# A change to a kernel

A Trainium2 kernel in raw Bass. Each change is traced through the code before it is run; then its result is given, and at the end why.

## The inputs

From the reference program:

~~~python
D_MODEL = 1024
BATCH = 1
SEQ = 256
DEPTH = 2
MEM_LEN = 256
MLA_HEADS = 8
MLA_NOPE = 64
MLA_ROPE = 32
MLA_V = 64
Q_LORA = 384
KV_LORA = 256
ROPE_THETA = 10000.0
Q_BLOCK = 128
HG_HEADS = 4
HG_KDIM = 128
HG_VDIM = 128
HG_CHUNK = 64
MEM_HEADS = 4
MEM_HDIM = 128
D_FF = 2816
N_BRANCH = 3
NORM_EPS = 1e-6
MLA_QK = MLA_NOPE + MLA_ROPE
HG_K = HG_HEADS * HG_KDIM
HG_V = HG_HEADS * HG_VDIM
MEM_W = MEM_HEADS * MEM_HDIM
IN_SPLITS = (Q_LORA, KV_LORA, MLA_ROPE, HG_K, HG_K, HG_V, HG_V, MEM_W, N_BRANCH * D_MODEL)
D_IN = sum(IN_SPLITS)
CHUNK = 64
MIX_WIDTH = D_MODEL
RWKV_HEADS = 8
RWKV_HEAD_DIM = 64
RWKV_WIDTH = RWKV_HEADS * RWKV_HEAD_DIM
DECAY_LORA = 64
ICL_LORA = 64
GATE_LORA = 128
RWKV_IN = 3 * RWKV_WIDTH + DECAY_LORA + ICL_LORA + GATE_LORA
RET_HEADS = 4
RET_QK_DIM = 64
RET_V_DIM = 128
RET_QK_WIDTH = RET_HEADS * RET_QK_DIM
RET_V_WIDTH = RET_HEADS * RET_V_DIM
RET_IN = 2 * RET_QK_WIDTH + 2 * RET_V_WIDTH
PROJ_WIDTH = RWKV_IN + RET_IN
LN_X_EPS = 64e-5
def setup_inputs(seed=0):
    out = dict(first_inputs(seed))
    for name, value in second_inputs(seed + 1).items():
        if name != "x":
            out[name + "_2"] = value
    return out
def setup_inputs(seed=0):
    import zlib
    import numpy as np
    out = dict(_drawn_inputs(seed))
    spreads = {}
    factors = {'q_lat_norm': 8.0,
     'kv_lat_norm': 6.675,
     'hg_out_norm': 3.937,
     'mem_norm': 8.0,
     'ffn2_norm': 2.922,
     'k_k_2': 3.215,
     'ln_x_b_2': 8.0}
    for name, (base, spread) in spreads.items():
        noise = np.random.default_rng([zlib.crc32(name.encode()), seed]).standard_normal(out[name].shape)
        drawn = base * np.exp(spread * noise) if base else spread * noise
        out[name] = __import__('jax').numpy.asarray(drawn.astype(out[name].dtype))
    for name, factor in factors.items():
        out[name] = (out[name] * factor).astype(out[name].dtype)
    return out
~~~

## The kernel

This version passes the check below. Parts that the changes do not touch are left out, as marked.

~~~python
from contextlib import ExitStack
import concourse.bass as bass
import numpy as np
from concourse import mybir
F32 = mybir.dt.float32
F32R = mybir.dt.float32r
BF16 = mybir.dt.bfloat16
I32 = mybir.dt.int32
U8 = mybir.dt.uint8
ALU = mybir.AluOpType
ACT = mybir.ActivationFunctionType
AX = mybir.AxisListType.X
P = 128
T = 256
# ... lines 15 to 20 left out
EPS = 1e-6
# ... lines 22 to 24 left out
QK = NOPE + ROPE
Q_LORA, KV_LORA = 384, 256
HG_H, HG_W = 4, 512
MEM_H, MEM_D = 4, 128
RW_H, RW_N, RW_W = 8, 64, 512
CHUNK = 64
RET_H, RET_K, RET_V = 4, 64, 128
# ... lines 32 to 48 left out
    def after(self, eng, name, key=0):
# ... lines 50 to 118 left out
VEC1 = [("ffn1_norm", 8), ("mix_norm", 8), ("ffn2_norm", 8), ("q_lat_norm", 3), ("kv_lat_norm", 2),
        ("hg_lower_bounds", 4), ("hg_out_norm", 1), ("mem_norm", 8)]
# ... lines 121 to 131 left out
COL1, COL2 = columns(VEC1), columns(VEC2)
def program(nc, ins, out, plan, counted, const_at):
# ... lines 134 to 137 left out
    with ExitStack() as ctx:
        def sb(name, shape, dt=F32):
            return ctx.enter_context(nc.sbuf_tensor(name, shape, dt))
        sig = Signals(nc, ctx, plan, counted)
        sem, done, after = sig.sem, sig.done, sig.after
        raw = sb("raw", [P, SLOTS, UNIT])
        w_hi = sb("w_hi", [P, SLOTS, UNIT], F32R)
        w_lo = sb("w_lo", [P, SLOTS, UNIT], F32R)
        x = sb("x", [P, DC, T])
        x_hl = sb("x_hl", [P, DC, 2, T], F32R)
        x_hi, x_lo = x_hl[:, :, 0, :], x_hl[:, :, 1, :]
        rms = sb("rms", [P, T])
        rms_col = sb("rms_col", [P, TT])
        var = sb("var", [P, T])
        cst = sb("cst", [P, ins["constants"].shape[1]])
        mask_u8 = sb("mask_u8", [P, 8 * P + 12 * CHUNK], U8)
        vec = sb("vec", [P, DEPTH * (N1 + N2) + N2])
        cur = sb("cur", [P, N2])
# ... lines 156 to 162 stand in the diff
        base = (nc.sbuf_base + 31) // 32 * 32
        slots = (nc.sbuf_usable_end - base) // 4096
        arena = sb("arena", [P, slots * 1024 + (base - nc.sbuf_base) // 4])
        def at(name, slot, shape, dt=F32):
            return nc.alloc_sbuf_tensor_at(name, [shape[0], *shape[1:]], dt, offset=base + int(slot * 4096))
        ps = ctx.enter_context(nc.psum_tensor("ps", [P, 8, 512], F32))
        def C(name):
            o, n = const_at[name]
# ... lines 171 to 177 left out
        unit_used = sem("unit_used")
# ... lines 179 to 200 left out
        def split_hi(act, q, slot):
            act.wait_ge(raw_full[slot], q * 16 + 16)
            act.wait_ge(unit_used, q * 3 + slot + 1)
            nc.scalar.copy(w_hi[:, slot, :], raw[:, slot, :]).then_inc(hi_ready, 1)
        def split_lo(dve, q, slot):
            dve.wait_ge(hi_ready, q * 3 + slot + 1)
            nc.vector.tensor_tensor(w_lo[:, slot, :], raw[:, slot, :], w_hi[:, slot, :].bitcast(F32),
                                    ALU.subtract).then_inc(lo_ready, 1)
# ... lines 209 to 212 left out
        def mm3(out_ap, wh, wl, ah, al, first, last, moving_w=False):
            for n, (w, a) in enumerate(((wh, ah), (wh, al), (wl, ah))):
# ... lines 215 to 221 left out
        def tile3(slot, off, width):
            return w_hi[:, slot, off:off + width], w_lo[:, slot, off:off + width]
        sq = at("sq", 0, [P, DC // 2, 2, T])
        def x_hi_act(act, n, p, gain):
            act.wait_ge(x_new, n * 4 + p + 1)
            for c in (2 * p, 2 * p + 1):
                nc.scalar.activation(x_hi[:, c, :], x[:, c, :], ACT.Copy, scale=gain(c)).then_inc(xhi_ready, 1)
            nc.scalar.activation(sq[:, p, :, :], x[:, 2 * p:2 * p + 2, :], ACT.Square).then_inc(sq_ready, 1)
        def x_lo_dve(dve, n, p, gain):
            for c in (2 * p, 2 * p + 1):
                dve.wait_ge(xhi_ready, n * 8 + c + 1)
                nc.vector.scalar_tensor_tensor(out=x_lo[:, c, :], in0=x[:, c, :], scalar=gain(c),
                                               in1=x_hi[:, c, :].bitcast(F32), op0=ALU.mult,
                                               op1=ALU.subtract).then_inc(xg_ready, 1)
# ... lines 236 to 242 left out
        def norm_act(act, n, q):
# ... lines 244 to 246 left out
            nc.scalar.activation(var[:, :], var[:, :], ACT.Sqrt).then_inc(sqrt_ready, 1)
        def norm_dve(dve, n, q, bank=6):
            dve.wait_ge(stats_done, n + 1)
            nc.vector.tensor_scalar(var[:, :], ps[:, bank, 0:T], 1.0 / D, EPS, ALU.mult, ALU.add).then_inc(var_ready, 1)
# ... lines 251 to 253 left out
            nc.vector.reciprocal(rms[:, :], var[:, :]).then_inc(rms_ready, 1)
# ... lines 255 to 280 left out
        def ffn_act(act, q, f, n, gain, gain_at, extra):
# ... lines 282 to 284 left out
            def high(i, a=0):
                act.wait_ge(h_done, f * FP + i + 1)
                nc.scalar.copy(h_hi[a][:, :, :], hid[:, :, :]).then_inc(hh_done, 1)
            nc.scalar.preload_act_table_set("silu_and_others")
# ... lines 289 to 310 left out
        def ffn_dve(dve, q, f, n, gain, gain_src, gain_at, extra):
# ... lines 312 to 330 left out
            def low(i, a=0):
                dve.wait_ge(hh_done, f * FP + i + 1)
                nc.vector.tensor_tensor(h_lo[a][:, :, :], hid[:, :, :], h_hi[a][:, :, :].bitcast(F32),
                                        ALU.subtract).then_inc(hl_done, 1)
# ... lines 335 to 364 left out
            if gain_at is not None:
                nc.vector.tensor_copy(cur[:, 0:gain_src.shape[1]], gain_src).then_inc(cur_ready, 1)
# ... lines 367 to 459 left out
        def prologue_act(act):
# ... lines 461 to 465 left out
            nc.scalar.activation(var[:, :], var[:, :], ACT.Sqrt).then_inc(mem_sqrt, 1)
            act.wait_ge(lb_ready, 1)
            nc.scalar.activation(lb_tmp[:, 0:2, :], lb_tmp[:, 0:2, :], ACT.Exp).then_inc(lb_ln, 1)
            act.wait_ge(lb_ready, 2)
            nc.scalar.activation(lb_tmp[:, :, :], lb_tmp[:, :, :], ACT.Ln).then_inc(lb_ln, 1)
            act.wait_ge(ang_ready, 1)
            nc.scalar.activation(rope_sin[:, :], rope_sin[:, :], ACT.Sin)
            nc.scalar.activation(rope_cos[:, :], rope_cos[:, :], ACT.Sin).then_inc(rope_ready, 1)
        def prologue_dve(dve):
            count = [0]
            def step(ins_):
                ins_.then_inc(pro, 1)
                count[0] += 1
                dve.wait_ge(pro, count[0])
# ... lines 480 to 485 stand in the diff
            dve.wait_ge(turned_vec, 1)
            for n in range(3):
                step(nc.vector.tensor_copy(vec[:, VEC_AT[n]:VEC_AT[n] + ROWS[n]], ps[:, 4, n * P:n * P + ROWS[n]]))
            for p in range(DC // 2):
                dve.wait_ge(turned_mem, p + 1)
                nc.vector.tensor_copy(memn[:, 2 * p:2 * p + 2, :], pair(p)).then_inc(memt_ready, 1)
            dve.wait_ge(mem_sum, 1)
            nc.vector.tensor_scalar(var[:, :], ps[:, 5, 0:T], 1.0 / D, EPS, ALU.mult, ALU.add).then_inc(mem_var, 1)
            TS, TTo = nc.vector.tensor_scalar, nc.vector.tensor_tensor
            h0, h1 = (vec[:, l * N1 + COL1["hg_lower_bounds"]:][:, 0:HG_H] for l in range(DEPTH))
            p0, p1 = lb_tmp[:, 0, :], lb_tmp[:, 1, :]
            t2 = lb_tmp[:, 2, :]
            step(TTo(t2, h0, h1, ALU.max))
            step(TTo(p0, h0, t2, ALU.subtract))
            step(TTo(p1, h1, t2, ALU.subtract))
            dve.sem_inc(lb_ready, 1)
            dve.wait_ge(lb_ln, 1)
            step(TTo(t2, p0, p1, ALU.add))
            step(nc.vector.reciprocal(t2, t2))
            step(TTo(p0, p0, t2, ALU.mult))
            step(TTo(p1, p1, t2, ALU.mult))
            step(TTo(p1, p0, p1, ALU.add))
            for l, p in enumerate((p0, p1)):
                step(TTo(lb_small[:, l, :], p, p0, ALU.subtract))
            step(TS(lb_small[:, 6:8, :], lb_small[:, 0:2, :], -1.0, 1.0, ALU.mult, ALU.add))
            step(TS(lb_tmp[:, 0:2, :], lb_small[:, 0:2, :], 1e-19, None, ALU.max))
            step(TS(lb_tmp[:, 2:4, :], lb_small[:, 6:8, :], 1e-19, None, ALU.max))
            step(TS(lb_small[:, 2:4, :], lb_small[:, 0:2, :], 1e-19, -1e30, ALU.is_lt, ALU.mult))
            dve.sem_inc(lb_ready, 1)
            dve.wait_ge(lb_ln, 2)
            step(TTo(lb_small[:, 2:4, :], lb_small[:, 2:4, :], lb_tmp[:, 0:2, :], ALU.add))
            step(nc.vector.tensor_copy(lb_small[:, 4:6, :], lb_tmp[:, 2:4, :]))
            step(nc.vector.tensor_copy(ang[:, :], pos_i[:, :]))
            step(nc.vector.tensor_scalar(ang[:, :], ang[:, :], C("inv_freq"), None, ALU.mult))
            for dst, shift, quarter in ((rope_sin, 0.0, 0.0), (rope_cos, 0.25, np.pi / 2)):
                step(nc.vector.tensor_scalar(turns[:, :], ang[:, :], 1.0 / (2 * np.pi), shift, ALU.mult, ALU.add))
                step(nc.vector.tensor_scalar(turns[:, :], turns[:, :], 12582912.0, 12582912.0, ALU.add,
                                             ALU.subtract))
# ... lines 524 to 527 left out
                step(nc.vector.scalar_tensor_tensor(out=dst[:, :], in0=turns[:, :], scalar=-first, in1=ang[:, :],
                                                    op0=ALU.mult, op1=ALU.add))
                step(nc.vector.scalar_tensor_tensor(out=dst[:, :], in0=turns[:, :], scalar=-second, in1=dst[:, :],
                                                    op0=ALU.mult, op1=ALU.add))
                step(nc.vector.scalar_tensor_tensor(out=dst[:, :], in0=turns[:, :], scalar=-third, in1=dst[:, :],
                                                    op0=ALU.mult, op1=ALU.add))
                if quarter:
                    step(nc.vector.tensor_scalar(dst[:, :], dst[:, :], float(quarter), None, ALU.add))
                step(nc.vector.tensor_scalar(dst[:, :], dst[:, :], 3.1415925, -3.1415925, ALU.min, ALU.max))
            dve.sem_inc(ang_ready, 1)
            dve.wait_ge(mem_sqrt, 1)
            step(nc.vector.reciprocal(var[:, :], var[:, :]))
            for c in range(DC):
                step(nc.vector.tensor_tensor(memn[:, c, :], memn[:, c, :], var[:, :], ALU.mult))
            split_lo(dve, 0, 0)
            split_lo(dve, 0, 1)
        def signal(name):
            def one(ins_, key=None):
                if key is None:
                    key = ("step", sig.steps)
# ... lines 548 to 553 left out
        def V(ins_, key=None, then=False):
            own = vector_sig(ins_, key)
            if key is None or then:
                after(nc.vector, "vector_done", own)
        def A(ins_, key=None, then=False):
            own = scalar_sig(ins_, key)
            if key is None or then:
                after(nc.scalar, "scalar_done", own)
# ... lines 562 to 565 left out
        def need(eng, **keys):
            for name, key in keys.items():
                for k in (key if isinstance(key, list) else [key]):
                    after(eng, name + "_done", k)
        def uq_(q, j):
            return q + j // 3, j % 3
        def bank2(b):
            return ps[:, b:b + 2, :].rearrange("p b (a t) -> p (b a) t", a=2)
        def bank4(b):
            return ps[:, b:b + 4, :].rearrange("p b (a t) -> p (b a) t", a=2)
        U_MK, U_MV, U_C, U_HF, U_MQ, U_HQ, U_HI, U_UQ, U_OM, U_UKV, U_HG, U_OA, U_OH, U_OUT = (
            0, 2, 4, 7, 9, 11, 13, 17, 21, 23, 28, 32, 36, 38)
        U_GATE = {"m": (15, 16, 19, 20), "a": (24, 25, 26, 27), "h": (30, 31, 34, 35)}
        O_KR = Q_LORA + KV_LORA
# ... lines 580 to 582 left out
        O_GATE = O_MQ + MEM_H * MEM_D
# ... lines 584 to 587 left out
        mq_t = at("mq_t", 11, [P, MEM_H, T])
# ... lines 589 to 596 left out
        c_all_r = at("c_all_r", 0, [P, 2, T])
        kr = at("kr", 1.5, [P, T])
# ... lines 599 to 617 left out
        hg_gate = at("hg_gate", 10, [P, HG_H, T])
        o_hg = at("o_hg", 17, [P, HG_H, T])
        o_hg_sq = at("o_hg_sq", 18, [P, HG_H, T])
        o_hg_r = at("o_hg_r", 0, [P, HG_H, T])
        oh_hi = at("oh_hi", 13, [P, 4, T], F32R)
        oh_lo = at("oh_lo", 14, [P, 4, T], F32R)
        gates = {b: [at(f"gates_{b}{i}", slot, [P, 4, T]) for i, slot in enumerate(slots_)]
# ... lines 625 to 630 left out
        stat = sb("stat", [P, 32])
        idle = sb("idle", [P, 25])
        lb_cur = sb("lb_cur", [P, 3, HG_H])
        def mix1_sp(sp, l, n, q):
# ... lines 635 to 640 left out
            def gate(b, p):
                unit(U_GATE[b][p], from_w("w_in", D, O_GATE + "ahm".index(b) * D + p * 256, 256), DC, 256)
# ... lines 643 to 648 left out
            for u, c0 in ((U_HF, O_HF), (U_MQ, O_MQ), (U_HQ, O_HQ), (U_HI, O_HI)):
# ... lines 650 to 653 left out
            for h in range(2):
                unit(U_UQ + h, from_w("w_uq", Q_LORA, h * 384, 384), 3, 384)
# ... lines 656 to 661 left out
            sp.dma_start(raw[:, s, 1024:2048].rearrange("p (k n) -> p k n", k=2),
                         from_w("w_uv", KV_LORA, 0, 512)).then_inc(sem("uv_loaded"), 16)
            unit(U_UKV, from_w("w_uk", KV_LORA, 0, 512), 2, 512)
# ... lines 665 to 683 left out
        def mix1_pool(pool, l, n, q):
            need(pool, vector="g_cum")
            for lev, h in enumerate(LEVELS + (128,)):
# ... lines 687 to 692 left out
                G(nc.gpsimd.tensor_tensor(dl, mid, lo_, ALU.subtract))
# ... lines 694 to 696 left out
                else:
                    G(nc.gpsimd.tensor_tensor(du, up_, mid, ALU.subtract), ("d", lev))
# ... lines 699 to 705 left out
        def mem_hi():
            for c in range(DC):
                o = COL1["mem_norm"] + c
                A(nc.scalar.activation(mg_hi[:, c, :], memn[:, c, :], ACT.Copy, scale=cur[:, o:o + 1]), ("mg_hi", c))
        def mem_lo():
            for c in range(DC):
                need(nc.vector, scalar=("mg_hi", c))
                o = COL1["mem_norm"] + c
                V(nc.vector.scalar_tensor_tensor(out=mg_lo[:, c, :], in0=memn[:, c, :], scalar=cur[:, o:o + 1],
                                                 in1=mg_hi[:, c, :].bitcast(F32), op0=ALU.mult, op1=ALU.subtract),
                  ("mg_lo", c))
        def mix1_act(act, l, n, q):
            def split(j):
                split_hi(act, *uq_(q, j))
            def used(j):
                unit_done(act, *uq_(q, j))
            def exp_level(lev):
                need(act, pool=("d", lev))
                A(nc.scalar.activation(hg_d[:, :, :], hg_d[:, :, :], ACT.Exp), ("e", lev))
# ... lines 725 to 727 left out
            def softmax(s, src, heads, width, m_at, key):
                for h in range(heads):
                    A(nc.scalar.activation(s[:, h, 0:width], src(h), ACT.Exp, bias=stat[:, m_at + h:m_at + h + 1],
                                           accum_out=stat[:, m_at + 16 + h:m_at + 17 + h]), (key, h))
            def values(h):
                used(U_HI + h)
                for tt in range(TT):
                    A(nc.scalar.activation(hg_v[:, tt, h * 256:(h + 1) * 256], ps[:, 6 + h, tt * T:(tt + 1) * T],
                                           ACT.Copy, scale=rms_col[:, tt:tt + 1]), ("hg_v", h, tt))
            def merged_high(p):
                need(act, vector=("merged", "h", p))
                A(nc.scalar.copy(m_hi[:, 2 * p:2 * p + 2, :], gate_pair("m", p)), ("m_hi", p))
            exp_tables = "natural_log_exp_and_others"
            split(2)
            for h in range(2):
                used(U_MK + h)
                A(nc.scalar.copy(mem_k[:, 2 * h:2 * h + 2, :], pair(4 + h)), ("mem_k", h))
                split(3 + h)
            act.wait_ge(var_ready, n + 1)
            nc.scalar.activation(var[:, :], var[:, :], ACT.Sqrt).then_inc(sqrt_ready, 1)
            for h in range(2):
                used(U_MV + h)
                A(nc.scalar.copy(mem_v[:, :, h * 256:(h + 1) * 256],
                                 ps[:, 6 + h, :].rearrange("p (a n) -> p a n", a=2)), ("mem_v", h))
                split(5 + h)
            split(7)
            split(8)
            split(9)
            need(act, vector="c_all")
# ... lines 757 to 765 stand in the diff
            split(12)
            for c in range(5):
                need(act, vector=("c_norm", c))
                o = (COL1["q_lat_norm"] + c) if c < 3 else (COL1["kv_lat_norm"] + c - 3)
                A(nc.scalar.activation(c_hi[:, c, :], c_all[:, c, :], ACT.Copy, scale=cur[:, o:o + 1]), ("c_hi", c))
            need(act, vector="log_k")
            A(nc.scalar.activation(hg_k[:, :, :], hg_k[:, :, :], ACT.Exp), "hg_k_exp")
            split(13)
            need(act, vector="ab_diff")
            A(nc.scalar.activation(hg_d[:, :, :], hg_d[:, :, :], ACT.Abs))
            A(nc.scalar.activation(hg_d[:, :, :], hg_d[:, :, :], ACT.Exp, scale=-1.0))
            A(nc.scalar.activation(hg_d[:, :, :], hg_d[:, :, :], ACT.Ln, bias=1.0), "ln2")
# ... lines 778 to 788 left out
            nc.scalar.preload_act_table_set(exp_tables)
# ... lines 790 to 794 left out
            A(nc.scalar.copy(om_hi[:, :, :], bank2(0)), "om_hi")
            for h in range(2):
                used(U_UQ + h)
                for b in range(2):
                    o = 4 * h + 2 * b
                    A(nc.scalar.copy(q_t[0:QK, o:o + 2, :], pair((2, 0)[h] + b)[0:QK]), ("q_t", h, b))
                split(20 + h)
            nc.scalar.preload_act_table_set(exp_tables)
# ... lines 803 to 807 left out
            nc.scalar.preload_act_table_set(exp_tables)
# ... lines 809 to 815 left out
            for b in range(4):
                A(nc.scalar.copy(k_t[0:NOPE, 2 * b:2 * b + 2, :], pair(2 + b)[0:NOPE]), ("k_t", b))
            for tt in range(TT):
                A(nc.scalar.copy(v_mla[:, tt, :], ps[:, tt, :]), ("v_mla", tt))
# ... lines 820 to 833 left out
            for b in range(2):
                A(nc.scalar.copy(p_k0[:, 4 * b:4 * b + 4, P:T],
                                 ps[:, 2 + b, :].rearrange("p (h t) -> p h t", h=4)), ("p_k0", b))
            sigmoid("a", 1)
            split(32)
            need(act, tensor="o_mla")
            A(nc.scalar.copy(oa_hi[:, :, :], bank2(2)), "oa_hi")
            need(act, vector="hgate")
            A(nc.scalar.activation(hg_gate[:, :, :], hg_gate[:, :, :], ACT.Silu), "hg_gate")
# ... lines 843 to 865 stand in the diff
                x_hi_act(act, n + 1, p, gain_of(0, 2))
        def rms_n(k):
            return rms[:, :].unsqueeze(1).broadcast_to([P, k, T])
        col_tmp = at("col_tmp", 18, [P, TT, P])
        def rms_columns():
            V(nc.vector.tensor_tensor(col_tmp[:, :, :], rms[:, :].rearrange("p (a t) -> p a t", a=TT),
                                      ident.unsqueeze(1).broadcast_to([P, TT, P]), ALU.mult))
            V(nc.vector.tensor_reduce(rms_col[:, :], col_tmp[:, :, :], AX, ALU.add), "rms_col")
        def mix1_dve(dve, l, n, q):
            def split(j):
                split_lo(dve, *uq_(q, j))
            def used(j):
                unit_done(dve, *uq_(q, j))
            TTo, TS, STT = nc.vector.tensor_tensor, nc.vector.tensor_scalar, nc.vector.scalar_tensor_tensor
# ... lines 880 to 884 left out
            def neg(at_, heads, key):
                V(TS(stat[:, at_:at_ + heads], stat[:, at_:at_ + heads], -1.0, None, ALU.mult), key)
            def normalise(s, at_, heads, width, exp_key, key):
                need(dve, scalar=(exp_key, heads - 1))
                V(nc.vector.reciprocal(stat[:, at_:at_ + heads], stat[:, at_:at_ + heads]))
                V(TTo(s, s, stat[:, at_:at_ + heads].unsqueeze(2).broadcast_to([P, heads, width]), ALU.mult), key)
# ... lines 891 to 900 left out
            def gate(b, p, bank):
                used(U_GATE[b][p])
                V(TTo(gate_pair(b, p), pair(bank), rms_n(2), ALU.mult), ("gate", b, p))
            def merge(b, p, bank):
                if p % 2:
                    used({"m": U_OM, "a": U_OA, "h": U_OH}[b] + p // 2)
                else:
                    need(dve, tensor=("o", b, p))
                need(dve, scalar=("gate", b, p // 2))
                if b == "m":
                    V(TTo(gate_pair(b, p), pair(bank), gate_pair(b, p), ALU.mult), ("merged", b, p))
                else:
                    V(TTo(prod[:, :, :], pair(bank), gate_pair(b, p), ALU.mult))
                    V(TTo(gate_pair("m", p), gate_pair("m", p), prod[:, :, :], ALU.add), ("merged", b, p), True)
            def merged_low(p):
                need(dve, scalar=("m_hi", p))
                V(TTo(m_lo[:, 2 * p:2 * p + 2, :], gate_pair("m", p), m_hi[:, 2 * p:2 * p + 2, :].bitcast(F32),
                      ALU.subtract), ("m_lo", p))
# ... lines 919 to 921 left out
            TS(var[:, :], ps[:, 3, 0:T], 1.0 / D, EPS, ALU.mult, ALU.add).then_inc(var_ready, 1)
            split(4)
            dve.wait_ge(sqrt_ready, n + 1)
            nc.vector.reciprocal(rms[:, :], var[:, :]).then_inc(rms_ready, 1)
# ... lines 926 to 930 left out
            used(U_C + 2)
            V(TTo(c_all[:, 0:4, :], bank2(0), rms_n(4), ALU.mult))
            V(TTo(c_all[:, 4, :], ps[:, 2, 0:T], rms[:, :], ALU.mult))
            V(TTo(kr[0:QK, :], ps[0:QK, 2, T:2 * T], rms[0:QK, :], ALU.mult), "c_all")
            split(9)
            split(10)
            used(U_HF + 1)
            V(TTo(g_cum[:, :, :], bank2(4), rms_n(4), ALU.mult), "z", True)
            split(11)
            r = slice(NOPE, QK)
# ... lines 941 to 957 stand in the diff
                o = (COL1["q_lat_norm"] + c) if c < 3 else (COL1["kv_lat_norm"] + c - 3)
                V(STT(out=c_lo[:, c, :], in0=c_all[:, c, :], scalar=cur[:, o:o + 1],
                      in1=c_hi[:, c, :].bitcast(F32), op0=ALU.mult, op1=ALU.subtract), ("c_lo", c))
# ... lines 961 to 969 stand in the diff
            need(dve, scalar="ln2")
            V(TTo(hg_kq[:, :, :], hg_kq[:, :, :], hg_d[:, :, :], ALU.add))
            for h in range(HG_H):
                V(nc.vector.tensor_tensor_scan(g_cum[:, h, :], C("reset128"), hg_kq[:, h, :], 0.0, ALU.mult,
                                               ALU.add), "g_cum" if h == HG_H - 1 else ("g_cum", h))
            split(14)
            need(dve, tensor="s_mem")
# ... lines 977 to 980 left out
            used(U_HQ + 1)
            V(TTo(hg_q[:, :, :], bank2(4), rms_n(4), ALU.mult), "hq")
# ... lines 983 to 994 left out
            V(TTo(om_lo[:, :, :], bank2(0), om_hi[:, :, :].bitcast(F32), ALU.subtract), "om_lo")
# ... lines 996 to 1009 left out
            merge("m", 0, 4)
            merge("m", 1, 5)
            split(24)
            take_level(3)
            merge("m", 2, 0)
            merge("m", 3, 1)
            split(25)
            V(TTo(k_t[r, :, :], kr[r, :].unsqueeze(1).broadcast_to([ROPE, MLA_H, T]),
# ... lines 1018 to 1022 left out
            scale = QK ** -0.5
            causal8 = C("causal").unsqueeze(1).broadcast_to([P, MLA_H, P])
            need(dve, tensor="s_q0")
            V(STT(out=s_q0[:, :, :], in0=bank_heads(4, 2), scalar=scale, in1=causal8, op0=ALU.mult, op1=ALU.add),
# ... lines 1027 to 1030 left out
            V(STT(out=s_q1[:, :, P:T], in0=bank4(0)[:, :, P:T], scalar=scale, in1=causal8, op0=ALU.mult,
                  op1=ALU.add))
            V(TS(s_q1[:, :, 0:P], bank4(0)[:, :, 0:P], scale, None, ALU.mult), "s_q1", True)
# ... lines 1034 to 1049 left out
            need(dve, tensor="t_q1")
            V(nc.vector.tensor_copy(p_k1[:, :, :], bank_heads(4, 2)), "p_k1")
            used(U_HG + 1)
            V(TTo(hg_gate[:, :, :], bank2(0), rms_n(4), ALU.mult), "hgate")
            split(32)
            need(dve, tensor="o_hg")
            V(nc.vector.tensor_copy(o_hg[:, :, :], bank2(6)), "o_hg")
            need(dve, scalar="oa_hi")
# ... lines 1058 to 1097 stand in the diff
                                        ALU.add).then_inc(x_new, 1)
                x_lo_dve(dve, n + 1, h, gain_of(0, 2))
                if h < 3:
                    split(41 + h)
            sq_sum_dve(dve, n + 1)
        def project(pe, q, j, cols, rhs_hi, rhs_lo, k, width, outs, first_wait=None):
            q_, s = uq_(q, j)
            unit_split(pe, q_, s)
            started = set()
            for i in range(k):
                if first_wait:
                    first_wait(i)
                for off, o, bank in outs:
                    last = mm3(o, *tile3(s, i * width + off, P), rhs_hi[:, i, :], rhs_lo[:, i, :],
# ... lines 1112 to 1114 left out
        def project_rows(pe, q, j, a_hi, a_lo, k, base_, width, outs, signal_unit=True):
# ... lines 1116 to 1118 left out
            for i in range(k):
                wh, wl = tile3(s, base_ + i * width, width)
# ... lines 1121 to 1131 left out
        def mix1_pe(pe, l, n, q):
            def w_in(j, bank):
                project(pe, q, j, 256, x_hi, x_lo, DC, 256, cols2(bank))
            def gate(b, p, bank):
                w_in(U_GATE[b][p], bank)
# ... lines 1137 to 1187 left out
            tensor_sig(mm(ps[:, 0, 0:T], C("rot_mla")[0:QK, :], kr[0:QK, :]), "kr_rot")
            pe.wait_ge(rms_ready, n + 1)
            need(pe, scalar="c_sq")
            for c in range(5):
                last = mm(ps[:, 3, 0:T] if c < 3 else ps[:, 3, T:2 * T], C("ones"), c_sq[:, c, :], c == 0, c == 4)
            tensor_sig(last, "c_stats")
            need(pe, scalar=("mem_v", 1))
            w_in(U_MQ, 6)
# ... lines 1196 to 1202 stand in the diff
                    last = mm(ps[:, i // 2, (i % 2) * T:(i % 2 + 1) * T], mq_t[:, h, qt * P:(qt + 1) * P],
                              mem_k[:, h, :], i % 2 == 0, i % 2 == 1)
            tensor_sig(last, "s_mem")
            w_in(U_HQ + 1, 5)
            for h in range(2):
                project_rows(pe, q, U_HI + h, x_hi, x_lo, DC, 0, 256,
                             [(ps[:, 6 + h, 0:T], 0, h), (ps[:, 6 + h, T:2 * T], 1, h)])
            need(pe, vector="hq")
# ... lines 1211 to 1310 left out
            tensor_sig(last, "o_mla")
            need(pe, vector=("a", 7))
            for h in range(HG_H):
                o = ps[:, 6 + h // 2, (h % 2) * T:(h % 2 + 1) * T]
                v = lambda tt: hg_v[:, tt, h * P:(h + 1) * P]
                mm(o[:, 0:P], v(0), hg_a[:, 2 * h, :], h % 2 == 0, False)
                mm(o[:, P:T], v(0), hg_a128[:, h, :], False, False)
                last = mm(o[:, P:T], v(1), hg_a[:, 2 * h + 1, :], False, h % 2 == 1)
# ... lines 1319 to 1329 stand in the diff
            need(pe, vector=("gate", "h", 1))
            gate("h", 2, 0)
            gate("h", 3, 1)
            need(pe, vector=["oh_lo", ("merged", "a", 1)])
            branch("h", U_OH, 0, oh_hi, oh_lo, 4)
            need(pe, vector=("merged", "a", 3))
            branch("h", U_OH, 1, oh_hi, oh_lo, 2)
            need(pe, vector=("gate", "h", 3))
# ... lines 1338 to 1365 left out
        ret_s = [at(f"ret_s{a}", slot, [P, 2, 3, P]) for a, slot in enumerate((11, 16))]
# ... lines 1367 to 1369 left out
        o_ret_sq = at("o_ret_sq", 6, [P, RET_H, T])
# ... lines 1371 to 1388 left out
        state = sb("state", [P, 4, CHUNK])
# ... lines 1390 to 1395 left out
        def c2(name, c):
            o = COL2[name] + c
            return cur[:, o:o + 1]
# ... lines 1399 to 1439 left out
        def mix2_act(act, l, n, q):
            def split(j):
                split_hi(act, *uq_(q, j))
            def used(j):
                unit_done(act, *uq_(q, j))
            def shifted(pad, dst, mu, key):
                need(act, vector=key + "_pad")
                for c in range(4):
                    A(nc.scalar.activation(dst[:, c, :], pad[:, c, 1:T + 1], ACT.Copy,
                                           scale=omm[:, mu + c:mu + c + 1]), (key + "_own", c))
            def scaled(dst, src, gain, key):
                for c in range(4):
                    A(nc.scalar.activation(dst[:, c, :], src[:, c, :], ACT.Copy, scale=c2(gain, c)), (key, c))
# ... lines 1453 to 1456 left out
            nc.scalar.activation(var[:, :], var[:, :], ACT.Sqrt).then_inc(sqrt_ready, 1)
            nc.scalar.preload_act_table_set("sigmoid_and_others")
# ... lines 1459 to 1463 left out
            A(nc.scalar.copy(la_hi[:, :, :], la[:, :, :]), "la_hi")
# ... lines 1465 to 1467 left out
            used(U_UP)
            for c in range(4):
                A(nc.scalar.activation(sig_w[:, c, :], half(4, c), ACT.Sigmoid, bias=c2("w0", c)), ("sig_w", c))
            for c in range(4):
                A(nc.scalar.activation(rate[:, c, :], half(6, c), ACT.Sigmoid, bias=c2("a0", c)), ("rate", c))
            A(nc.scalar.copy(g_t[:, :, :], bank2(0)), "g_t")
# ... lines 1474 to 1479 left out
            for c in range(4):
                A(nc.scalar.activation(coef[:, c, :], rate[:, c, :], ACT.Identity, scale=c2("k_a", c),
                                       bias=omm[:, 14 + c:15 + c]), ("coef", c))
            split(7)
            need(act, vector="kk_var")
            A(nc.scalar.activation(head_stat[0:8, :], head_stat[0:8, :], ACT.Sqrt), "kk_sqrt")
            nc.scalar.preload_act_table_set("natural_log_exp_and_others")
            split(8)
            need(act, vector="g_sum")
            A(nc.scalar.activation(e_g[:, :, :], decay[:, :, :], ACT.Exp, scale=-DECAY_RATE), "e_g")
            A(nc.scalar.activation(e_ng[:, :, :], decay[:, :, :], ACT.Exp, scale=DECAY_RATE), "e_ng")
# ... lines 1491 to 1499 left out
            A(nc.scalar.copy(v_nat[:, :, :], ps[:, 4:6, :]), "v_nat")
            A(nc.scalar.copy(z_low[:, :, :, :], mask16("ident64")), "z_low")
            A(nc.scalar.copy(z_up[:, :, :, :], mask16("ident64")), "z_up")
            for h in range(2):
                used(U_RV + h)
                for tt in range(TT):
                    A(nc.scalar.activation(ret_v[:, tt, h * 256:(h + 1) * 256], ps[:, 6 + h, tt * T:(tt + 1) * T],
                                           ACT.Copy, scale=rms_col[:, tt:tt + 1]), ("ret_v", h, tt))
                split(13 + h)
            need(act, tensor="n")
            for hp in range(2):
                A(nc.scalar.copy(n_low[:, hp, :, :], bank8(hp)), ("n_low", hp))
            def level_copy(i, hp):
                need(act, tensor=("w1", i, hp))
                A(nc.scalar.copy(w1[:, hp, :, :], bank8(4 + hp)), ("w1", i, hp))
            def natural(dst, bank, key):
                need(act, tensor=key)
                A(nc.scalar.copy(dst[:, :, :], ps[:, bank:bank + 2, :]), key)
            for i in range(2):
                level_copy(i, 0)
                level_copy(i, 1)
            level_copy(2, 0)
            level_copy(2, 1)
            natural(akv, 6, "akv")
# ... lines 1524 to 1530 stand in the diff
            A(nc.scalar.activation(o_ret_sq[:, :, :], o_ret_sq[:, :, :], ACT.Exp, scale=-0.5), "o_ret_r")
            natural(a_nat, 6, "a_nat")
            level_copy(4, 0)
            level_copy(4, 1)
            natural(b_nat, 6, "b_nat")
            natural(k_nat, 0, "k_nat")
            need(act, tensor=("u0", 0))
            A(nc.scalar.copy(u_nat[:, 0, :], ps[:, 4, :]), "u_nat")
            need(act, tensor="w_t")
            for p in (1, 0):
                A(nc.scalar.copy(by_chunk(w_t, p), chunk_bank(p)), ("w_t", p))
            nc.scalar.preload_act_table_set("silu_and_others")
# ... lines 1543 to 1549 left out
            nc.scalar.preload_act_table_set("natural_log_exp_and_others")
            need(act, vector="ret_out")
            A(nc.scalar.copy(ret_hi[:, :, :], o_ret[:, :, :]), "ret_hi")
            need(act, tensor=("y", NCH - 1))
            A(nc.scalar.copy(by_chunk(y_t, 0), chunk_bank(2)), "y_t")
            for b in range(2):
                need(act, tensor=("y_centred", b))
                A(nc.scalar.activation(y_sq[:, 2 * b:2 * b + 2, :], pair(6 + b), ACT.Square), ("y_sq", b))
# ... lines 1558 to 1564 stand in the diff
                need(act, vector=("y_out", b))
                A(nc.scalar.copy(y_hi[:, 2 * b:2 * b + 2, :], y_t[:, 2 * b:2 * b + 2, :]), ("y_hi", b))
            for p in range(DC // 2):
                if p < 3:
                    split(17 + p)
                x_hi_act(act, n + 1, p, gain_of(1, 2))
        def mix2_dve(dve, l, n, q):
            def split(j):
                split_lo(dve, *uq_(q, j))
            def used(j):
                unit_done(dve, *uq_(q, j))
            TTo, TS, STT = nc.vector.tensor_tensor, nc.vector.tensor_scalar, nc.vector.scalar_tensor_tensor
            def padded(pad, src, k, key):
                V(TTo(pad[:, 0:k, 1:T + 1], src, rms_n(k), ALU.mult), key + "_pad", True)
            def shifted(pad, dst, mu, key):
                for c in range(4):
                    need(dve, scalar=(key + "_own", c))
                    V(STT(out=dst[:, c, :], in0=pad[:, c, 0:T], scalar=c2("shift_mu", mu + c), in1=dst[:, c, :],
# ... lines 1583 to 1588 left out
                                            bank8(bank)), key)
            def times(dst, src, key=None):
                V(TTo(dst[:, :, :], dst[:, :, :], src, ALU.mult), key, True)
            split(2)
            dve.wait_ge(stats_done, n + 1)
            TS(var[:, :], ps[:, 6, 0:T], 1.0 / D, EPS, ALU.mult, ALU.add).then_inc(var_ready, 1)
            for pad in pads:
                V(nc.vector.memset(pad[:, :, 0:1], 0.0))
# ... lines 1597 to 1604 stand in the diff
            used(U_LORA)
            padded(pads[0], pair(7), 2, "la")
            V(TTo(shift_diff[:, :, :], pads[0][:, 0:2, 0:T], pads[0][:, 0:2, 1:T + 1], ALU.subtract))
            for c in range(2):
                V(STT(out=la[:, c, :], in0=shift_diff[:, c, :], scalar=c2("shift_mu", 12 + c),
                      in1=pads[0][:, c, 1:T + 1], op0=ALU.mult, op1=ALU.add), ("la", 0) if c == 0 else "la")
            split(3)
            need(dve, scalar="la_hi")
            V(TTo(la_lo[:, :, :], la[:, :, :], la_hi[:, :, :].bitcast(F32), ALU.subtract), "la_lo")
            rms_columns()
            split(4)
            used(U_K + 1)
            padded(pads[1], bank2(2), 4, "k")
# ... lines 1618 to 1627 left out
            V(TS(head_stat[0:8, :], ps[0:8, 6, 0:T], 1e-24, None, ALU.max), "kk_var")
            used(U_R + 1)
            padded(pads[0], bank2(2), 4, "r")
            split(7)
            need(dve, scalar="kk_sqrt")
            V(nc.vector.reciprocal(head_stat[0:8, :], head_stat[0:8, :]), "kk_r")
# ... lines 1634 to 1636 left out
            used(U_V + 1)
            padded(pads[1], bank2(4), 4, "v")
            need(dve, tensor="kk_spread")
            times(kk, bank2(6), "kk_unit")
# ... lines 1641 to 1647 left out
            used(U_RQK + 1)
            V(TTo(rqk[:, :, :], bank2(0), rms_n(4), ALU.mult), "rqk", True)
            by_pos = lambda t: t[:, :, :].rearrange("p f (c t) -> p (f c) t", t=CHUNK)
            V(STT(out=by_pos(sig_w)[:, :, 1:], in0=by_pos(kk)[:, :, 1:], scalar=-1.0,
                  in1=by_pos(e_g)[:, :, 0:CHUNK - 1], op0=ALU.mult, op1=ALU.mult), "a_hat_rest")
            V(TS(by_pos(sig_w)[:, :, 0:1], by_pos(kk)[:, :, 0:1], -1.0, None, ALU.mult), "a_hat")
# ... lines 1654 to 1658 left out
            V(TTo(bonus[:, :, :], bank2(2), v_t[:, :, :], ALU.mult), "bonus")
            need(dve, tensor="rqk_rot")
            V(TTo(rqk_tmp[:, :, :], bank2(0), sin4, ALU.mult))
# ... lines 1662 to 1680 left out
            for i in range(len(LEVELS2)):
# ... lines 1682 to 1695 left out
                elif i == 1:
                    need(dve, tensor="o_ret")
                    V(nc.vector.tensor_copy(o_ret[:, :, :], bank2(6)), "o_ret")
            masked(s_rb, "incl_up64", "rb")
            def ret_gate(b):
                used(U_RG + b)
                V(TTo(ret_g[:, 2 * b:2 * b + 2, :], pair(b), rms_n(2), ALU.mult), ("ret_g", b))
# ... lines 1703 to 1719 left out
            for c in range(4):
                V(STT(out=bonus[:, c, :], in0=bonus[:, c, :], scalar=c2("ln_x_b", c), in1=g_t[:, c, :], op0=ALU.add,
                      op1=ALU.mult), ("gate_bias", c) if c < 3 else "gate_bias")
            need(dve, scalar="o_ret_r")
            times(o_ret, o_ret_sq[:, :, :])
# ... lines 1725 to 1738 left out
            V(TTo(ret_lo[:, :, :], o_ret[:, :, :], ret_hi[:, :, :].bitcast(F32), ALU.subtract), "ret_lo")
# ... lines 1740 to 1748 left out
            for b in range(2):
                need(dve, scalar=("y_hi", b))
                V(TTo(y_lo[:, 2 * b:2 * b + 2, :], y_t[:, 2 * b:2 * b + 2, :],
                      y_hi[:, 2 * b:2 * b + 2, :].bitcast(F32), ALU.subtract), ("y_lo", b))
            for h in range(4):
                if h:
                    split(16 + h)
                used(U_OUT2 + h)
# ... lines 1757 to 1760 left out
        def mix2_pe(pe, l, n, q):
# ... lines 1762 to 1858 left out
            def ret_scores(a):
                for i, (kt, qt) in enumerate(((0, 0), (0, 1), (1, 1))):
# ... lines 1861 to 1864 left out
            def first_fill(i):
# ... lines 1866 to 1876 left out
                elif i == 3:
                    ready(scalar="o_ret_ln", vector="r_hat")
# ... lines 1879 to 1882 left out
            def second_fill(i):
# ... lines 1884 to 1894 left out
                elif i == 2:
                    need(pe, scalar=["akv", "o_ret_sq"])
                    for b in range(2):
                        last = mm(ps[:, 6 + b, :], C("ones"), o_ret_sq[:, 2 * b:2 * b + 2, :])
# ... lines 1899 to 2057 left out
        def gain_of(blk, j):
            o = (COL2 if blk else COL1)[("ffn1_norm", "mix_norm", "ffn2_norm")[j]]
            return lambda c: cur[:, o + c:o + c + 1]
# ... lines 2061 to 2121 left out
        def _(dve):
# ... lines 2123 to 2130 left out
            nc.vector.tensor_copy(cur[:, 0:N1], vec[:, 0:N1]).then_inc(cur_ready, 1)
# ... lines 2132 to 2135 left out
            def between():
                dve.wait_ge(xg_ready, mid_stage * DC + DC)
                nc.vector.tensor_copy(cur[:, 0:N2], vec[:, DEPTH * N1:DEPTH * N1 + N2]).then_inc(cur_ready, 1)
# ... lines 2139 to 2141 left out
                for c in range(DC):
                    o = block_norm[0] + c
                    ins_ = nc.vector.scalar_tensor_tensor(out=x[:, c, :], in0=x[:, c, :], scalar=vec[:, o:o + 1],
# ... lines 2145 to 2182 left out
_INS = ["x", "mem", "positions", "ffn1_norm", "w_ffn1_in", "w_ffn1_out", "mix_norm", "w_in", "q_lat_norm",
        "kv_lat_norm", "w_uq", "w_uk", "w_uv", "w_o_mla", "hg_lower_bounds", "hg_out_norm", "w_o_hg", "mem_norm",
# ... lines 2185 to 2203 left out
~~~

## The check

Each version is built for the chip and then run in the instruction-level simulator with its race detector on. The run must end, and the outputs must be finite and agree with the reference within bounds. A version can fail by a data race, a semaphore race, a deadlock, NaN or inf, wrong values, a read of memory that it has not written, or a refusal by the build. The simulator fills memory that was never written with NaN and refuses most reads of bytes that still belong to an earlier tile. The race detector takes semaphore waits and drains, with what follows from them, as order. Queue order serves between TensorE's matmuls and transposes, except in the row-tile case below; on another engine it does not order a compute instruction's write after an earlier compute instruction's read, whatever the distance. It also counts as data races, when nothing orders them, two engines on one PSUM bank and 32-partition quadrant, reads included; two matmuls from different row tiles of one tiling mode into one bank and quadrant; and two Pool instructions in which different Q7 cores both read or both write the same 16 partitions, the cores being counted from each operand's start partition. A wait on an engine's compute instruction covers its earlier compute instructions. Most reads of SBUF or PSUM bytes last written under another tensor's name are refused, padding included.

## Change 1, to the kernel above

~~~diff
--- before.py
+++ after.py
@@ -156,7 +156,8 @@
         memn = sb("memn", [P, DC, T])
         rope_cos = sb("rope_cos", [P, T])
         rope_sin = sb("rope_sin", [P, T])
-        omm = sb("omm", [P, 20])
+        omm = sb("omm", [P, 18])
+        eps_cols = sb("eps_cols", [P, 2])
         lb_small = sb("lb_small", [P, 8, HG_H])
         lb_tmp = sb("lb_tmp", [P, 4, HG_H])
         zero_w = sb("zero_w", [P, P], BF16)
@@ -480,6 +481,8 @@
             dve.wait_ge(sem("raw_clear"), 1)
             dve.wait_ge(ld, 16 * N_LD)
             step(nc.vector.memset(vec[:, DEPTH * (N1 + N2):], 0.0))
+            step(nc.vector.memset(eps_cols[:, 0:1], EPS))
+            step(nc.vector.memset(eps_cols[:, 1:2], 64e-5))
             for p in range(DC // 2):
                 dve.wait_ge(turned_x, p + 1)
                 nc.vector.tensor_copy(x[:, 2 * p:2 * p + 2, :], pair(p)).then_inc(x_new, 1)
@@ -757,9 +760,14 @@
             A(nc.scalar.activation(c_sq[:, :, :], c_all[:, :, :], ACT.Square), "c_sq")
             split(10)
             split(11)
-            need(act, vector="c_var")
-            A(nc.scalar.activation(c_all_r[:, :, :], c_all_r[:, :, :], ACT.Sqrt), "c_sqrt")
             nc.scalar.preload_act_table_set(exp_tables)
+            need(act, tensor="c_stats")
+            for a, width in enumerate((Q_LORA, KV_LORA)):
+                A(nc.scalar.activation(c_all_r[:, a, :], ps[:, 3, a * T:(a + 1) * T], ACT.Ln, scale=1.0 / width,
+                                       bias=eps_cols[:, 0:1]), ("c_ln", a))
+            need(act, scalar=("c_ln", 1))
+            A(nc.scalar.activation(c_all_r[:, :, :], c_all_r[:, :, :], ACT.Exp, scale=-0.5), "c_r")
+            need(act, vector="z")
             A(nc.scalar.activation(hg_d[:, :, :], g_cum[:, :, :], ACT.Abs))
             A(nc.scalar.activation(hg_d[:, :, :], hg_d[:, :, :], ACT.Exp, scale=-1.0))
             A(nc.scalar.activation(hg_d[:, :, :], hg_d[:, :, :], ACT.Ln, bias=1.0), "ln1")
@@ -843,23 +851,25 @@
             need(act, vector="o_hg")
             A(nc.scalar.activation(o_hg_sq[:, :, :], o_hg[:, :, :], ACT.Square), "o_hg_sq")
             split(33)
+            nc.scalar.preload_act_table_set(exp_tables)
+            need(act, tensor="o_hg_stats")
+            A(nc.scalar.activation(o_hg_r[:, :, :], bank2(6), ACT.Ln, scale=1.0 / P, bias=eps_cols[:, 0:1]))
+            A(nc.scalar.activation(o_hg_r[:, :, :], o_hg_r[:, :, :], ACT.Exp, scale=-0.5), "o_hg_r")
             split(34)
-            need(act, vector="o_hg_var")
-            A(nc.scalar.activation(o_hg_r[:, :, :], o_hg_r[:, :, :], ACT.Sqrt), "o_hg_sqrt")
+            need(act, vector="o_hg_out")
+            A(nc.scalar.copy(oh_hi[:, :, :], o_hg[:, :, :]), "oh_hi")
             sigmoid("h", 0)
             split(35)
             split(36)
             split(37)
-            need(act, vector="o_hg_out")
-            A(nc.scalar.copy(oh_hi[:, :, :], o_hg[:, :, :]), "oh_hi")
             split(38)
             sigmoid("h", 1)
             split(39)
             merged_high(0)
             merged_high(1)
-            split(40)
             merged_high(2)
             merged_high(3)
+            split(40)
             for p in range(DC // 2):
                 if p < 3:
                     split(41 + p)
@@ -941,17 +951,16 @@
             need(dve, tensor="kr_rot")
             V(TTo(kr_rot[r, :], ps[r, 0, 0:T], rope_sin[r, :], ALU.mult))
             V(TTo(kr[r, :], kr[r, :], rope_cos[r, :], ALU.mult), "kr")
-            need(dve, tensor="c_stats")
-            V(TS(c_all_r[:, 0, :], ps[:, 3, 0:T], 1.0 / Q_LORA, EPS, ALU.mult, ALU.add))
-            V(TS(c_all_r[:, 1, :], ps[:, 3, T:2 * T], 1.0 / KV_LORA, EPS, ALU.mult, ALU.add), "c_var")
-            need(dve, scalar="c_sqrt")
-            V(nc.vector.reciprocal(c_all_r[:, :, :], c_all_r[:, :, :]))
+            need(dve, scalar="c_r")
             for c in range(5):
                 V(TTo(c_all[:, c, :], c_all[:, c, :], c_all_r[:, c // 3, :], ALU.mult), ("c_norm", c))
             need(dve, scalar="ln1")
             V(STT(out=hg_kq[:, :, :], in0=g_cum[:, :, :], scalar=0.0, in1=hg_d[:, :, :], op0=ALU.min,
                   op1=ALU.subtract))
             V(TTo(hg_k[:, :, :], hg_kq[:, :, :], g_cum[:, :, :], ALU.subtract), "log_k", True)
+            used(U_MQ + 1)
+            V(STT(out=mq_t[:, :, :], in0=bank2(6), scalar=MEM_D ** -0.5, in1=rms_n(4), op0=ALU.mult,
+                  op1=ALU.mult), "mq")
             split(12)
             for c in range(5):
                 need(dve, scalar=("c_hi", c))
@@ -961,9 +970,6 @@
             V(TTo(hg_kq[:, :, :], hg_kq[:, :, :], per_head(1), ALU.add))
             V(TTo(hg_d[:, :, :], hg_kq[:, :, :], per_head(0), ALU.subtract), "ab_diff", True)
             V(TTo(hg_kq[:, :, :], hg_kq[:, :, :], per_head(0), ALU.max))
-            used(U_MQ + 1)
-            V(STT(out=mq_t[:, :, :], in0=bank2(6), scalar=MEM_D ** -0.5, in1=rms_n(4), op0=ALU.mult,
-                  op1=ALU.mult), "mq")
             split(13)
             need(dve, scalar="hg_k_exp")
             V(TTo(hg_k[:, :, :], hg_k[:, :, :], per_head(2), ALU.mult), "hg_k")
@@ -1058,40 +1064,36 @@
             V(TTo(oa_lo[:, :, :], bank2(2), oa_hi[:, :, :].bitcast(F32), ALU.subtract), "oa_lo")
             gate("h", 0, 0)
             split(33)
+            o = COL1["hg_out_norm"]
+            need(dve, scalar="o_hg_r")
+            V(TTo(o_hg[:, :, :], o_hg[:, :, :], o_hg_r[:, :, :], ALU.mult))
+            need(dve, scalar="hg_gate")
+            V(STT(out=o_hg[:, :, :], in0=o_hg[:, :, :], scalar=cur[:, o:o + 1], in1=hg_gate[:, :, :],
+                  op0=ALU.mult, op1=ALU.mult), "o_hg_out")
             gate("h", 1, 1)
             split(34)
-            need(dve, tensor="o_hg_stats")
-            V(TS(o_hg_r[:, :, :], bank2(6), 1.0 / P, EPS, ALU.mult, ALU.add), "o_hg_var")
+            need(dve, scalar="oh_hi")
+            V(TTo(oh_lo[:, :, :], o_hg[:, :, :], oh_hi[:, :, :].bitcast(F32), ALU.subtract), "oh_lo")
             merge("a", 0, 4)
             merge("a", 1, 5)
             split(35)
-            need(dve, scalar="o_hg_sqrt")
-            V(nc.vector.reciprocal(o_hg_r[:, 0:2, :], o_hg_r[:, 0:2, :]))
             merge("a", 2, 2)
             merge("a", 3, 3)
             split(36)
-            V(nc.vector.reciprocal(o_hg_r[:, 2:4, :], o_hg_r[:, 2:4, :]))
             gate("h", 2, 0)
             split(37)
-            V(TTo(o_hg[:, :, :], o_hg[:, :, :], o_hg_r[:, :, :], ALU.mult))
-            o = COL1["hg_out_norm"]
-            need(dve, scalar="hg_gate")
-            V(STT(out=o_hg[:, :, :], in0=o_hg[:, :, :], scalar=cur[:, o:o + 1], in1=hg_gate[:, :, :],
-                  op0=ALU.mult, op1=ALU.mult), "o_hg_out")
             gate("h", 3, 1)
-            need(dve, scalar="oh_hi")
-            V(TTo(oh_lo[:, :, :], o_hg[:, :, :], oh_hi[:, :, :].bitcast(F32), ALU.subtract), "oh_lo")
             split(38)
             merge("h", 0, 4)
             merge("h", 1, 5)
-            split(39)
             merged_low(0)
+            merge("h", 2, 2)
             merged_low(1)
-            merge("h", 2, 2)
-            split(40)
             merge("h", 3, 3)
             merged_low(2)
+            split(39)
             merged_low(3)
+            split(40)
             for h in range(4):
                 used(U_OUT + h)
                 nc.vector.tensor_tensor(x[:, 2 * h:2 * h + 2, :], pair((0, 1, 6, 7)[h]), x[:, 2 * h:2 * h + 2, :],
@@ -1196,7 +1198,7 @@
             w_in(U_MQ + 1, 7)
             need(pe, vector="z")
             w_in(U_HQ, 4)
-            need(pe, vector=["mq", "c_var", "kr"])
+            need(pe, vector=["mq", "kr"], scalar=("c_ln", 1))
             for qt in range(TT):
                 for h in range(MEM_H):
                     i = qt * MEM_H + h
@@ -1319,11 +1321,11 @@
             tensor_sig(last, "o_hg")
             need(pe, vector="hgate")
             gate("h", 0, 0)
-            gate("h", 1, 1)
             need(pe, scalar="o_hg_sq", vector="o_hg")
             for p in range(2):
                 last = mm(ps[:, 6 + p, :], C("ones"), o_hg_sq[:, 2 * p:2 * p + 2, :])
             tensor_sig(last, "o_hg_stats")
+            gate("h", 1, 1)
             need(pe, vector="oa_lo")
             branch("a", U_OA, 0, oa_hi, oa_lo, 4)
             branch("a", U_OA, 1, oa_hi, oa_lo, 2)
@@ -1524,7 +1526,7 @@
             need(act, vector="o_ret")
             A(nc.scalar.activation(o_ret_sq[:, :, :], o_ret[:, :, :], ACT.Square), "o_ret_sq")
             need(act, tensor="o_ret_sum")
-            A(nc.scalar.activation(o_ret_sq[:, :, :], bank2(6), ACT.Ln, scale=1.0 / P, bias=omm[:, 19:20]), "o_ret_ln")
+            A(nc.scalar.activation(o_ret_sq[:, :, :], bank2(6), ACT.Ln, scale=1.0 / P, bias=eps_cols[:, 0:1]), "o_ret_ln")
             level_copy(3, 0)
             level_copy(3, 1)
             need(act, scalar="o_ret_ln")
@@ -1558,7 +1560,7 @@
             for b in range(2):
                 need(act, tensor=("y_sum", b))
                 A(nc.scalar.activation(y_rstd[:, 2 * b:2 * b + 2, :], pair(4 + b), ACT.Ln, scale=1.0 / RW_N,
-                                       bias=omm[:, 18:19]))
+                                       bias=eps_cols[:, 1:2]))
                 A(nc.scalar.activation(y_rstd[:, 2 * b:2 * b + 2, :], y_rstd[:, 2 * b:2 * b + 2, :], ACT.Exp,
                                        scale=-0.5), ("y_r", b))
             for b in range(2):
@@ -1597,8 +1599,6 @@
             mu0, ka0 = COL2["shift_mu"], COL2["k_a"]
             V(TS(omm[:, 0:14], cur[:, mu0:mu0 + 14], -1.0, 1.0, ALU.mult, ALU.add))
             V(TS(omm[:, 14:18], cur[:, ka0:ka0 + 4], -1.0, 1.0, ALU.mult, ALU.add))
-            V(nc.vector.memset(omm[:, 18:19], 64e-5))
-            V(nc.vector.memset(omm[:, 19:20], EPS))
             dve.wait_ge(sqrt_ready, n + 1)
             nc.vector.reciprocal(rms[:, :], var[:, :]).then_inc(rms_ready, 1)
             dve.wait_ge(rms_ready, n + 1)
~~~

### Trace

1. Hunks in order.
- Allocation: `omm` shrinks from 20 to 18 columns; new `eps_cols` is [P, 2].
- Prologue DVE: two memsets of `eps_cols`, through `step`.
- mix1 ACT, first: the `c_var`/`c_sqrt` pair becomes Ln from bank 3 into `c_all_r`, then Exp (`c_r`); a wait on `z` is added.
- mix1 ACT, second: Ln and Exp from banks 6-7 into `o_hg_r`; `oh_hi` moves ahead of `sigmoid("h", 0)`; `split(40)` moves after `merged_high(3)`.
- mix1 DVE, first: `c_var` and its reciprocal go; `mq` moves before `split(12)`.
- mix1 DVE, second: `o_hg_out` and `oh_lo` move up; the merges and splits 39 and 40 are reordered.
- mix1 PE: the `c_var` wait becomes `("c_ln", 1)`; `o_hg_stats` moves before `gate("h", 1, 1)`.
- mix2: biases come from `eps_cols`; two `omm` memsets go.

2. Allocation. 20 columns become 18 + 2, so 80 bytes stay 80 except for any padding. The total cannot be formed, because `UNIT` and the constants width are left out.
Is any read of `omm` beyond column 17 left? The readers were `omm[:, 18:19]` and `omm[:, 19:20]`, both replaced. `omm[:, 14 + c:15 + c]` ends at column 17.

3. Who writes `eps_cols` before the first read? Both columns are memset, and each `step` makes DVE wait on `pro` before its next instruction. Every later DVE increment therefore follows them, beginning with the `x_new` of the first x copy. ACT passes such waits long before mix1. Column 0 holds EPS and column 1 holds 64e-5. The o_ret Ln took column 19 (EPS) and now takes column 0; the y Ln took column 18 (64e-5) and now takes column 1. The values match.

4. `c_all_r`. Does ACT read bank 3 in order? `need(act, tensor="c_stats")` covers the five matmuls. Columns 0:T hold c<3, scaled by 1/384; T:2T holds the other two, scaled by 1/256.
Ln reads fp32 PSUM with a [P, 1] SBUF bias and an immediate scale, which the ScalarE pages of the Trainium skill permit. The Ln pair are two instructions; `need(act, scalar=("c_ln", 1))` covers both before the in-place Exp. DVE waits on `c_r` before `c_norm`, and that wait also covers the Square that read `c_all`.

5. What do the bytes at slot 0 hold when ACT now writes first? `sq` covers slots 0 to 2. Its DVE sum precedes `c_all`, which ACT has waited for; its PE use precedes `c_stats`. `kr` starts at 1.5 while `c_all_r` ends at 0.5. Both halves are written before Exp reads them, under that name.

6. Does another engine enter bank 3 during the Ln? PE writes banks 0 to 3 next in the `s_mem` loop (i = 0 to 7, bank i // 2). It waits on `mq`, `kr` and `("c_ln", 1)`. The last releases bank 3, and `kr` covers the earlier DVE reads of banks 0 to 2. Between them come only `w_in` into 6, 7 and 4. The removed `c_var` wait is replaced.

7. ACT's Abs reads `g_cum`. The old `c_var` wait covered the write; the new `need(act, vector="z")` names it. The old wait also covered `kr` and `kr_rot`; nothing printed puts `hg_d` on either.

8. Could moving `mq` make a cycle? `used(U_MQ + 1)` waits for unit 10. PE needs both splits of 9 and 10: ACT issues `split(10)` before the Ln, and DVE has `split(9)`, `split(10)`, `split(11)` earlier. PE also needs `("mem_v", 1)`, earlier on ACT, and `z` only for unit 11. Unit 10 depends on nothing after DVE's wait. ACT's `ln1` depends on `z` and `c_stats`. No cycle.
PE's wait on `mq` now covers less of DVE. HQ+1 goes to bank 5, last read at `z`; HI goes to 6 and 7, which `mq` itself reads. `mq_t` is slot 11; the slots of `c_all` and `c_hi` are left out.

9. `o_hg` chain, run by hand. PE: unit 30 to bank 0, then stats into 6 and 7, then unit 31 to bank 1. ACT `split(33)` needs unit 30, then Ln needs `o_hg_stats`, which needs `o_hg_sq` and `o_hg`, both earlier. The Ln has no key, so `A` waits for it before Exp.
DVE passes `split(33)`, waits on `o_hg_r`, multiplies (keyless, so waited), and signals `o_hg_out`. ACT's `split(34)` needs unit 31, which PE reaches without DVE's new work. DVE `gate("h", 1, 1)` waits for unit 31, `split(34)` follows hi(34), then `oh_hi` needs `o_hg_out`, already issued. It closes.

10. Are banks 6-7 free for the ACT read? PE's stats wait on DVE's `o_hg` copy out of them. The next printed use of 6 and 7 is the final projection, behind `oh_lo`, which follows `oh_hi`, which follows the Ln on ACT. Ordered.

11. Later splits. ACT `sigmoid("h", 0)` would need gates h 0 and 1, both before DVE's `split(34)`. `split(35)` needs unit 32 and `split(36)` unit 33, both of branch a, which needs only `oa_lo` and splits 32 and 33. PE's unit 34 has split 34. Unit 35 needs DVE `split(35)`, after merges a 0 and 1, whose inputs are branch a.
Branch h needs `oh_lo`, merged a 1 and split 36; then merged a 3 and split 37. DVE's `gate("h", 2, 0)` before `split(37)` needs unit 34, issued before branch h. No cycle.

12. The tail. DVE: merges h 0 and 1, low 0, merge 2, low 1, merge 3, low 2, split 39, low 3, split 40. ACT: splits 38 and 39 (the latter needs unit 36), highs 0 to 3, split 40 (unit 37). Low 0 waits for high 0, which follows merge h 0. High 3 needs merge h 3, issued before low 2. DVE `split(39)` finds hi(39) done, and hi(40) follows high 3 without needing low 3. Unit 38 needs split 38 and the m parts, no split later than 39. It terminates.

13. Were the moved writes protected by the old positions? `oh_hi` (slot 13) used to follow `split(37)`, hence unit 33, so PE had finished with `oa_hi` and `oa_lo`. Now it follows only unit 31. If either `oa` buffer lay in slots 13 or 14, the write would race with branch a. Those addresses are left out.
The printed neighbours are apart: `mq_t` 11, `hg_gate` 10, `o_hg` 17, `o_hg_sq` 18, `o_hg_r` 0. `prod` cannot share with `oh`, since merge h 0 writes it while branch h 1 may still read `oh`. Likewise `merged_high(2)` loses the unit 37 guard; the slot of `m_hi` is left out. Neither is shown to overlap.

14. Slot 0 again for `o_hg_r`: ACT has waited on `o_hg` and `o_hg_stats`, covering earlier DVE and PE work. DVE's later `oa_lo` and gate h 0 write buffers still live afterwards, which the old `o_hg_r` could not have overlain.

15. Weighing. No printed line gives a race, a cycle or a stale read. The riskiest new access is the earlier ACT write of `oh_hi`, whose data is ordered by `need(act, vector="o_hg_out")`, with overlays unseen. The bank 3 read is closed by `scalar=("c_ln", 1)`. The forecast is a pass, with a data race over an unseen overlay as the remaining risk.

Verdict before the run: it passes the check (chance of passing: 80 in 100).

### Result

The version passed the check. It also gave the right result on a Trainium2 chip.

## Why change 1 passed

A near version failed with a data race:

~~~text
RaceCondition: Single-core race (core 0)
READ(g_cum_84) without proper synchronization with prior op WRITE(g_cum_84) which is DVE instruction #212, but this READ is only synchronized with DVE instructions through #209.
Prior Instruction I-3504 : DVE TensorTensor wait:S[unit_used]>=R[DVE_tmp_3501] out=[dt.float32@g_cum_84_set:[[1024, 128], [1, 1024]]] in=[dt.float32@ps_set+2048:[[4096, 128], [1, 1024]], dt.float32@rms_set:[[256, 128], [0, 4], [1, 256]]] op=AluOpType.mult  update:S[vector_done]++1
[cut]
~~~

From that version to this one:

~~~diff
--- before.py
+++ after.py
@@ -768,4 +768,5 @@
             need(act, scalar=("c_ln", 1))
             A(nc.scalar.activation(c_all_r[:, :, :], c_all_r[:, :, :], ACT.Exp, scale=-0.5), "c_r")
+            need(act, vector="z")
             A(nc.scalar.activation(hg_d[:, :, :], g_cum[:, :, :], ACT.Abs))
             A(nc.scalar.activation(hg_d[:, :, :], hg_d[:, :, :], ACT.Exp, scale=-1.0))
~~~

The rule comes from the code and the message: a dropped wait must be replaced for every write that it covered and that a later reader relies on with no other wait reaching it. The old `need(act, vector="c_var")` stood on a DVE instruction issued after the `"z"` write of `g_cum`, so by the check's rule that a wait covers earlier instructions it also ordered ACT's Abs read of `g_cum`.

The change drops it. The new `need(act, tensor="c_stats")` does not reach that far: the PE lines printed before `c_stats` wait on no `z`. PE names `need(pe, vector="z")` only after `w_in(U_MQ + 1, 7)`. What keeps the version right is `need(act, vector="z")`, directly before the Abs.

The near version differs by that line alone. Its message names the pair: I-3504, the DVE TensorTensor that writes `g_cum_84` from `ps` and `rms`, instruction #212, against a READ "only synchronized with DVE instructions through #209". Counting back from `"z"` over `split(10)` and `split(9)` makes #209 likely the `kr` multiply keyed `"c_all"`, which ACT awaited earlier. The message does not print the reader's instruction; it is likely the ACT Abs.

The bank 3 read is kept separately. PE waits on `scalar=("c_ln", 1)`, and its wait on `"mq"` follows the Ln too, because DVE now issues `mq` after its waits on `"c_r"` and `"ln1"`. No run without the `("c_ln", 1)` wait is shown.

The trace in hindsight. Step 7 decided it: it saw that the old `c_var` wait covered the `g_cum` write and that `need(act, vector="z")` replaces it, which is the near version's fault exactly. Step 15 ranked `oh_hi` as the riskiest access, above `g_cum`. Steps 5, 8, 11 and 13 rested partly on left-out lines: the `sq` sum, the slots of `c_all` and `c_hi`, the body of `sigmoid`, and the addresses of `oa_hi`, `oa_lo` and `m_hi`. The pass settles, for the simulator, step 13's doubts about overlays under the earlier `oh_hi` and `m_hi` writes, and step 2's about space; the chip run gave the right result.

To carry over. When a computation moves from one engine to another and a cross-engine wait goes with it, list every earlier write on the signalling engine that the wait also covered, and check that each later reader still has a wait reaching that write.
